# A change to a kernel

A Trainium2 kernel in raw Bass for eight cores. Each change is traced through the code before it is run; then its result is given, and at the end why.

## The inputs

From the reference program:

~~~python
D_MODEL = 1024
BATCH = 1
SEQ = 2048
DEPTH = 1
CHUNK = 64
HEAD_DIM = 64
N_HEADS_A = 8
KV_A = 2
GROUP_A = N_HEADS_A // KV_A
WINDOW = 128
WINDOW_CHUNKS = WINDOW // CHUNK
N_HEADS_B = 8
Q_BLOCK = 128
WIDTH_A = N_HEADS_A * HEAD_DIM
WIDTH_B = N_HEADS_B * HEAD_DIM
MIX_WIDTH = WIDTH_A + WIDTH_B
D_FF = ((8 * D_MODEL + 3 * 256 - 1) // (3 * 256)) * 256
SPLITS = (WIDTH_A, KV_A * HEAD_DIM, KV_A * HEAD_DIM, WIDTH_B, WIDTH_B, WIDTH_B, N_HEADS_B)
IN_COLS = sum(SPLITS)
EPS = 1e-6
ATTN_SCALE = HEAD_DIM ** -0.5
NEG_INF = -1e30
kernel_name = 'hybrid_swa_sink_fox_adaln_block'
_drawn_inputs = setup_inputs
def setup_inputs(seed: int = 0) -> dict:
    key = jax.random.key(seed)
    ks = jax.random.split(key, 16)
    nrm = jax.random.normal
    D = D_MODEL
    return {
        'x': nrm(ks[0], (BATCH, SEQ, D), jnp.float32),
        'c': nrm(ks[1], (BATCH, D), jnp.float32),
        'w_ada': nrm(ks[2], (DEPTH, D, 6 * D), jnp.float32) * D ** -0.5,
        'b_ada': 0.02 * nrm(ks[3], (DEPTH, 6 * D), jnp.float32),
        'g_norm_mix': 1.0 + 0.02 * nrm(ks[4], (DEPTH, D), jnp.float32),
        'w_in': nrm(ks[5], (DEPTH, D, IN_COLS), jnp.float32) * D ** -0.5,
        'b_forget': jax.random.uniform(ks[6], (DEPTH, N_HEADS_B), jnp.float32, 1.0, 4.0),
        'sinks': 0.5 * nrm(ks[7], (DEPTH, N_HEADS_A), jnp.float32),
        'g_grp_a': 1.0 + 0.02 * nrm(ks[8], (DEPTH, WIDTH_A), jnp.float32),
        'g_grp_b': 1.0 + 0.02 * nrm(ks[9], (DEPTH, WIDTH_B), jnp.float32),
        'w_out': nrm(ks[10], (DEPTH, MIX_WIDTH, D), jnp.float32) * MIX_WIDTH ** -0.5,
        'g_norm_ffn': 1.0 + 0.02 * nrm(ks[11], (DEPTH, D), jnp.float32),
        'w_gate_up': nrm(ks[12], (DEPTH, D, 2 * D_FF), jnp.float32) * D ** -0.5,
        'w_down': nrm(ks[13], (DEPTH, D_FF, D), jnp.float32) * D_FF ** -0.5,
        'g_final': 1.0 + 0.02 * nrm(ks[14], (D,), jnp.float32),
    }
def setup_inputs(seed=0):
    import zlib
    import numpy as np
    out = dict(_drawn_inputs(seed))
    spreads = {}
    factors = {'g_norm_mix': 4.794,
     'sinks': 8.0,
     'g_grp_a': 7.115,
     'g_grp_b': 7.728,
     'g_norm_ffn': 4.846,
     'g_final': 2.917}
    for name, (base, spread) in spreads.items():
        noise = np.random.default_rng([zlib.crc32(name.encode()), seed]).standard_normal(out[name].shape)
        drawn = base * np.exp(spread * noise) if base else spread * noise
        out[name] = __import__('jax').numpy.asarray(drawn.astype(out[name].dtype))
    for name, factor in factors.items():
        out[name] = (out[name] * factor).astype(out[name].dtype)
    return out
~~~

## The kernel

This version passes the check below. Parts that the changes do not touch are left out, as marked.

~~~python
from contextlib import ExitStack
import concourse.bass as bass
from concourse import mybir
from concourse.alu_op_type import AluOpType as ALU
F32 = mybir.dt.float32
F32R = mybir.dt.float32r
ACT = mybir.ActivationFunctionType
AXX = mybir.AxisListType.X
CORES = 8
P = 128
D = 1024
S = 2048
HD = 64
HA, KVA, HB = 8, 2, 8
GA = HA // KVA
WA, WB = HA * HD, HB * HD
DFF = 2816
EPS = 1e-6
SCALE = HD ** -0.5
INV_SCALE = 8.0
NEG = -1e30
DT = D // P
NB = S // P
FT = DFF // P
CHUNK = 64
# ... lines 26 to 30 left out
GROUP = 4 * P
HALF = 2 * P
NG = S // GROUP
NPAIR = HB // 2
WU = P + HB // 2
FW = 3 * P
KG = 3
V_BADA, V_GMIX, V_GFFN, V_GGRP = 0, 16, 24, 32
V_ROWS = 40
RAW, MISC = 3, 3
def f32(ap):
    return ap.bitcast(F32)
# ... lines 43 to 48 left out
        self.ones = self.sbuf("ones", [P, P])
# ... lines 50 to 71 left out
class Plan:
    TILES_V = 6
    def __init__(self):
        self.dense = ([("q", n) for n in range(4)] + [("ka",)] + [("va", i) for i in range(3)]
                      + [("q", 4 + n) for n in range(4)])
# ... lines 77 to 82 left out
        base = [tick["v", g, 0, 0] for g in range(NG)]
        self.base = base
        self.units = [("a", 0, j, s) for j in range(4) for s in range(2)]
        at = [tick["va", 1] + u for u in range(8)]
        for g in range(NG):
            slots = range(2) if g < NG // 2 else range(1)
            starts = ([base[g] + 8 + 2 * n for n in range(8)] if g < NG // 2 else
                      [base[g] + 9, base[g] + 11, base[g] + 15, base[g] + 17])
# ... lines 91 to 96 stand in the diff
        for u, unit in enumerate(self.units):
            self.first_piece.append(len(self.pieces))
            n = 1 if unit[0] == "a" else 2
# ... lines 100 to 128 left out
        for n, (key, slot) in enumerate(U):
            self.w_free.append(held.get(slot))
            held[slot] = last_tick(key)
        NT = max(max(c_at), len(self.dense) - 1) + 2
        extra = {n: [] for n in range(NT)}
        loads = {n: [] for n in range(NT)}
        place = 0
        for n in range(3, len(U)):
            place = max(place, self.w_free[n] + 1)
# ... lines 138 to 163 left out
        self.stats = [(0, 3)] + [(3 + 4 * g, 4) for g in range(NG)]
        for g, first in {2: 2, 3: 6, 4: base[0]}.items():
            for i in range(4):
                b = self.stats[g][0] + i
                extra[first + i].append(("sq", b))
# ... lines 169 to 176 stand in the diff
        self.gates_at = {base[g] + 6: g for g in range(NG)}
        for g in range(NG):
            extra[base[g] + 4].append(("fd", g))
            loads[base[g] + 6].append(("nf", g))
        for u, (kind, g, p, s) in enumerate(self.units):
            if kind == "b" and s == (1 if g < NG // 2 else 0):
                extra[at[u] - 1].append(("mk", u))
        self.LATE = [3, 4, 2, 5]
# ... lines 185 to 198 stand in the diff
            if kind == "b":
                when = max(when, base[g] + 6)
            loads[when].append(("bias", u))
# ... lines 202 to 221 left out
        self.acc = ["tab", "scale", "shift", ("shift_end", 0), ("shift_end", 1)]
        for item in out:
# ... lines 224 to 237 left out
        self.A = {job: n for n, job in enumerate(self.acc)}
def stage_mix(k, d, y, gate_row, ahead, base):
    nc = k.nc
    plan = Plan()
    A, NU, units, dense = plan.A, plan.NU, plan.units, plan.dense
    NACC = 3
# ... lines 244 to 246 left out
    def at(name, shape, dt=F32, offset=None):
        size = 4
        for n in shape[1:]:
            size *= n
        if offset is None:
            offset = top[0]
            top[0] = -(-(offset + size) // 32) * 32
        return nc.alloc_sbuf_tensor_at(name, shape, dt, offset=offset)
# ... lines 255 to 266 left out
    bias = [at(f"bias{s}", [P, 2, GROUP]) for s in range(3)]
# ... lines 268 to 271 left out
    prob = [at(f"prob{s}", [P, 2, GROUP]) for s in range(2)]
# ... lines 273 to 282 left out
    late = at("late_sum", [P, D], offset=a_at)
    mask = at("mask", [P, GROUP], offset=a_at + D * 4)
    halves = at("halves", [P, HD])
# ... lines 286 to 302 stand in the diff
        sc = k.banks("p_sc", 2, st)
        tp = k.banks("p_tp", 2, st)
        o = k.banks("p_o", 1, st)[0]
    one = lambda names: {n: k.sem(n) for n in names.split()}
# ... lines 307 to 313 stand in the diff
    a_view = d["w_ada"].rearrange("o (p t) n -> p (o t) n", t=DT)
    hi_jobs = [n for n, job in enumerate(plan.acc) if job[0] in ("q", "ka", "va", "v", "k")]
    HI = {n: i for i, n in enumerate(hi_jobs)}
# ... lines 317 to 319 left out
        kind, g, w, slot = plan.halves[n]
# ... lines 321 to 324 left out
        kind, g, w, slot = plan.halves[n]
# ... lines 326 to 338 left out
    def unit_width(n):
        key = plan.wunits[n][0]
# ... lines 341 to 344 left out
    def raw_src(n):
        key = plan.wunits[n][0]
# ... lines 347 to 350 left out
    def job_out(job, bank):
# ... lines 352 to 358 left out
        if job[0] == "v":
            _, g, pn, b = job
            t0 = (NPAIR * g + 2 * pn) % Plan.TILES_V
            return (bank[:, 0:4 * HD].rearrange("p (a h c) -> p a h c", a=2, c=HD),
                    v_b[:, t0:t0 + 2, b, :, 0:HD], v_b[:, t0:t0 + 2, b, :, HD:2 * HD])
# ... lines 364 to 373 stand in the diff
            eng.wait_ge(E["s_done"], max(u for u, unit in enumerate(units) if unit[0:3] == ("b", g, p)) + 1)
        if job[0] == "v":
# ... lines 376 to 382 left out
    with nc.Block() as block:
        @block.sync
        def _(sp):
            def load_x(n):
                kind, g, w, _ = plan.halves[n]
                src = d["x_halo"] if kind == "halo" else d["x_half"][0 if kind == "own" else n - 1]
# ... lines 389 to 414 left out
            def load_rstd(g):
# ... lines 416 to 423 left out
                src = d["rs_rows"][g, 0:n, :].rearrange("n p -> (n p)").partition_broadcast(P)
                sp.dma_start(rr[g % 2][:, 0:n * P], src).then_inc(rr_in[g % 2], 16)
            def load_late(n):
                v, t = divmod(n, DT)
                if n >= MISC:
                    sp.wait_ge(E["late_acc"], n - MISC + 1)
                col = plan.LATE[v] * D
                sp.dma_start(misc[n % MISC][:, :], a_view[:, t, col:col + D]).then_inc(late_in[n % MISC], 16)
            def load_bias(u):
                kind, g, j, s = units[u]
                if u >= 3:
                    sp.wait_ge(E["l_done"], u - 2)
                if kind == "a":
                    src, dst = d["band"][s, j], bias[u % 3][:, :, 0:2 * P]
                else:
                    src, dst = d["nf_rows"][g, 2 * j:2 * j + 2, :].partition_broadcast(P), bias[u % 3][:, :, :]
                    sp.wait_ge(E["nf_saved"], 16 * (g + 1))
# ... lines 441 to 447 stand in the diff
            sp.dma_start(k.ident[:, :], d["ident"]).then_inc(E["consts_in"], 16)
            for s in range(1, 5):
# ... lines 450 to 480 left out
            for item in plan.items:
# ... lines 482 to 490 left out
                    load_rstd(item[1])
                elif item[0] == "bias":
                    load_bias(item[1])
                elif item[0] == "nf":
                    g = item[1]
                    sp.wait_ge(E["nf_ready"], g + 1)
                    sp.dma_start(d["nf_rows"][g].rearrange("h (b t) -> (h b) t", t=P), nf_sb[:, :]).then_inc(E["nf_saved"], 16)
                    if g:
                        sp.wait_ge(E["masked"], 4 * g)
                    else:
                        sp.wait_ge(E["p_done"], plan.first_piece[8])
                    sp.dma_start(mask[:, :], d["masks"][g]).then_inc(E["mask_in"], 16)
                elif item[0] == "late_in":
                    load_late(item[1])
                elif item[0] == "late0" or item[0] == "late1" and item[1] < 3:
                    v = 0 if item[0] == "late0" else item[1] + 1
                    sp.wait_ge(E["late_cleared"], v + 1)
                    col = plan.LATE[v] * D
                    sp.dma_start(late[0:1, :], d["b_ada"][:, col:col + D]).then_inc(E["late_in_row"], 16)
                    if v == 0:
                        sp.wait_ge(E["sq_done"], LAST_ST)
# ... lines 512 to 517 left out
        def _(pool):
            nc.gpsimd.memset(k.eps[:, :], EPS)
            def low_w(n):
                slot, w = plan.wunits[n][1], unit_width(n)
# ... lines 522 to 532 stand in the diff
                    pool.wait_ge(x_in[n % 2], load_count(n, 2))
                    pool.wait_ge(rr_in[g % 2], load_count(g, 2))
                    nc.gpsimd.tensor_tensor(xs[n % 2][:, :, :], xs[n % 2][:, :, :],
                                            rows.unsqueeze(1).to_broadcast([P, DT, HALF]), ALU.mult).then_inc(E["t1"], 1)
                elif item[0] == "hl":
                    _, n, i = item
# ... lines 539 to 543 left out
                elif item[0] == "mk":
                    u = item[1]
                    pool.wait_ge(bias_in[u % 3], load_count(u, 3))
                    pool.wait_ge(E["mask_in"], 16 * (units[u][1] + 1))
                    nc.gpsimd.tensor_tensor(bias[u % 3][:, :, :], bias[u % 3][:, :, :],
                                            mask[:, :].unsqueeze(1).to_broadcast([P, 2, GROUP]), ALU.add).then_inc(E["masked"], 1)
# ... lines 550 to 558 left out
        def _(pe):
# ... lines 560 to 568 left out
            def rows_of_rstd(g, bank):
                c0, n = plan.stats[g]
# ... lines 571 to 573 left out
            nc.tensor.transpose(acc[0][:, 0:V_ROWS], table[:, :], k.ident[0:V_ROWS, 0:V_ROWS]).then_inc(E["job_done"], 1)
# ... lines 575 to 593 left out
            def job(tick):
# ... lines 595 to 619 left out
                elif job[0] == "v":
                    _, g, pn, b = job
                    hh, hl, n_half = group_half(g, b // 2)
                    h_ready(n_half)
                    unit = plan.wunit["v", g, pn, 0]
# ... lines 625 to 631 left out
                else:
                    _, g, p, x = job
# ... lines 634 to 661 left out
            def transposes(q):
                u, hd = plan.pieces[q]
                if units[u][0] == "a":
                    pe.wait_ge(E["e_done"], 2 * u + 2)
                    src = [prob[u % 2][:, i // 2, i % 2 * P:(i % 2 + 1) * P] for i in range(4)]
                else:
                    pe.wait_ge(E["e_done"], 2 * u + hd + 1)
                    src = [prob[u % 2][:, hd, i * P:(i + 1) * P] for i in range(4)]
# ... lines 670 to 674 left out
            def products(q):
                u, hd = plan.pieces[q]
# ... lines 677 to 687 left out
                else:
                    pe.wait_ge(E["job_free"], A["v", g, j // 2, 3] + 1)
# ... lines 690 to 694 left out
            def combine(u):
# ... lines 696 to 700 left out
                last.then_inc(E["job_done"], 1)
            def gates(g):
# ... lines 703 to 712 stand in the diff
                    columns(A["l", v, 0], late, DT)
                else:
                    for half in range(2):
                        bank = bank_of(A["l", v, half])
                        nc.tensor.matmul(bank[:, :], k.ones[:, :], late[:, half * 512:(half + 1) * 512], start=True, stop=True)\
                          .then_inc(E["job_done"], 1)
            for item in plan.items:
                if item[0] == "job":
                    job(item[1])
                elif item[0] == "rt":
                    rows_of_rstd(item[1], bank_of(A["rt", item[1]])).then_inc(E["job_done"], 1)
# ... lines 724 to 736 left out
        def _(act):
# ... lines 738 to 741 left out
            def root(g):
                c0, n = plan.stats[g]
# ... lines 744 to 753 left out
            def high_fast(n, rows=range(DT)):
                hh, _, w = h_parts(n)
# ... lines 756 to 779 left out
            for item in plan.items:
# ... lines 781 to 788 left out
                elif item[0] == "h32":
                    _, n, i = item
                    act.wait_ge(E["t1"], slow_index(n) + 1)
                    for t in range(2 * i, 2 * i + 2):
                        last = nc.scalar.activation(xs[n % 2][:, t, :], xs[n % 2][:, t, :], ACT.Identity, bias=k.mod[:, t:t + 1],
                                                    scale=k.a_mix[:, t:t + 1])
                    last.then_inc(E["h32"], 1)
                elif item[0] == "hl":
                    _, n, i = item
                    rows = slice(i * DT // 2, (i + 1) * DT // 2)
                    act.wait_ge(E["h32"], 4 * (slow_index(n) + 1))
                    act.wait_ge(E["job_done"], A[dense[plan.slot_free[n]]] + 1)
                    nc.scalar.activation(h_parts(n)[0][:, rows, :], xs[n % 2][:, rows, :], ACT.Copy).then_inc(E["h_hi_slow"], 1)
                elif item[0] == "ev":
                    n = A[dense[item[1]]]
# ... lines 804 to 810 stand in the diff
                    if q >= 2:
                        act.wait_ge(E["p_done"], q - 1)
                    nc.scalar.activation(pt[q % 2][:, :, 0, :], tp[q % 2][:, :].rearrange("p (j q) -> p j q", q=P), ACT.Copy)\
                       .then_inc(E["h_done"], 1)
                elif item[0] == "exp":
# ... lines 816 to 831 stand in the diff
                    nc.scalar.activation(lsoft[:, :, :], lsoft[:, :, :], ACT.Exp, scale=-1.0).then_inc(E["f_act"], 1)
                    act.wait_ge(E["f_act"], 3 * g + 2)
                    nc.scalar.activation(lsoft[:, :, :], lsoft[:, :, :], ACT.Ln, bias=1.0).then_inc(E["f_act"], 1)
        @block.vector
        def _(dve):
            smalls = [0]
            def small(instr):
                smalls[0] += 1
                instr.then_inc(E["small"], 1)
            def after_small():
                dve.wait_ge(E["small"], smalls[0])
            def variance(g):
                c0, n = plan.stats[g]
                dve.wait_ge(E["sq_done"], c0 + n)
                nc.vector.tensor_scalar(var[:, c0:c0 + n], ss[:, c0:c0 + n], 1.0 / D, EPS, ALU.mult, ALU.add).then_inc(E["v_set"], 1)
            def newton(g):
                c0, n = plan.stats[g]
                c = slice(c0, c0 + n)
                dve.wait_ge(E["r_set"], g + 1)
                small(nc.vector.tensor_tensor(rt[:, c], rstd[:, c], rstd[:, c], ALU.mult))
                after_small()
                small(nc.vector.tensor_tensor(rt[:, c], rt[:, c], var[:, c], ALU.mult))
                after_small()
                small(nc.vector.tensor_scalar(rt[:, c], rt[:, c], -0.5, 1.5, ALU.mult, ALU.add))
                after_small()
                nc.vector.tensor_tensor(rstd[:, c], rstd[:, c], rt[:, c], ALU.mult).then_inc(E["rs_done"], 1)
# ... lines 858 to 866 left out
            def low(n, t):
                hh, hl, w = h_parts(n)
                dve.wait_ge(E["hi_f"], n * DT + t + 1)
                nc.vector.scalar_tensor_tensor(hl[:, t, 0:w], xs[n % 2][:, t, 0:w], k.mod[:, t:t + 1], f32(hh[:, t, 0:w]),
                                               ALU.add, ALU.subtract).then_inc(E["lo_f"], 1)
            def h_fast(n, ts=range(DT)):
                for t in ts:
                    scale_rows(n, range(t, t + 1))
                    if t >= ts.start + 2:
                        low(n, t - 2)
# ... lines 877 to 883 stand in the diff
                    dve.wait_ge(E["rs_saved"], 16 * g)
                return nc.vector.tensor_copy(rs_sb[0:n, :], bank[0:n, 0:P])
            dve.wait_ge(E["c_ready"], 1)
            for s in range(N_ADA - 1):
# ... lines 888 to 892 left out
                else:
                    dve.wait_ge(E["ada_acc"], s)
                    nc.vector.scalar_tensor_tensor(acc0[:, cols], ada[s % ADA_RING][:, :], k.c_act[:, s % DT:s % DT + 1], acc0[:, cols],
                                                   ALU.mult, ALU.add).then_inc(E["ada_acc"], 1)
                if s == 1:
                    dve.wait_ge(E["job_done"], 1)
                    nc.vector.tensor_copy(k.cols[:, :], acc[0][:, 0:V_ROWS]).then_inc(E["job_free"], 1)
# ... lines 900 to 909 left out
            nc.vector.tensor_tensor(k.mod[:, DT:2 * DT], acc[A["scale"] % NACC][:, 0:DT], b_cols[:, DT:2 * DT], ALU.add)\
              .then_inc(E["job_free"], 1)
            dve.wait_ge(E["job_free"], A["scale"] + 1)
# ... lines 913 to 915 left out
            dve.wait_ge(E["job_done"], A["shift"] + 1)
            nc.vector.tensor_tensor(k.mod[:, 0:DT], acc[A["shift"] % NACC][:, 0:DT], b_cols[:, 0:DT], ALU.add).then_inc(E["job_free"], 1)
            scale_rows(0, range(DT))
            for part in range(2):
                n, cols = A["shift_end", part], slice(part * DT // 2, (part + 1) * DT // 2)
                dve.wait_ge(E["job_done"], n + 1)
                dve.wait_ge(E["job_free"], A["shift"] + 1)
                nc.vector.tensor_tensor(k.mod[:, cols], acc[n % NACC][:, cols], k.mod[:, cols], ALU.add).then_inc(E["job_free"], 1)
                dve.wait_ge(E["job_free"], n + 1)
                for t in range(cols.start, cols.stop):
# ... lines 926 to 932 stand in the diff
            def logits(u):
# ... lines 934 to 947 stand in the diff
                    dve.wait_ge(E["masked"], 1 + len([v for v in range(u) if units[v][0] == "b"
                                                      and units[v][3] == (1 if units[v][1] < NG // 2 else 0)]))
# ... lines 950 to 976 stand in the diff
                    dve.wait_ge(E["job_done"], A["c", u - 1] + 1)
                nc.vector.reduce_sum(out_t[:, :, :], o[:, :].rearrange("p (h a q) -> p h q a", h=2, a=2), AXX)\
                  .then_inc(E["r_done"], 1)
            def output(u):
                kind, g, j, s = units[u]
                n = A["c", u]
                bank = acc[n % NACC]
# ... lines 984 to 995 stand in the diff
                        last = nc.vector.tensor_scalar(y[:, s, col[hd]:col[hd] + HD], bank[:, hd * HD:(hd + 1) * HD],
                                                       inv[:, hd:hd + 1], None, ALU.mult)
                    last.then_inc(E["job_free"], 1)
# ... lines 999 to 1017 stand in the diff
                    last = nc.vector.scalar_tensor_tensor(part, part, alpha[:, u, hd:hd + 1], bank[:, hd * HD:(hd + 1) * HD],
                                                          ALU.mult, ALU.add)
                last.then_inc(E["job_free"], 1)
                if last_group:
                    dve.wait_ge(E["job_free"], n + 1)
                    for hd in range(2):
                        part = y[:, s, col[hd]:col[hd] + HD]
                        nc.vector.tensor_scalar(part, part, inv[:, hd:hd + 1], None, ALU.mult)
            def forget(g):
# ... lines 1027 to 1051 stand in the diff
                    dve.wait_ge(E["job_done"], A["rt", g] + 1)
                    keep_rows(g, acc[A["rt", g] % NACC]).then_inc(E["job_free"], 1)
                elif item[0] == "ev":
                    job = dense[item[1]]
                    n = A[job]
# ... lines 1057 to 1067 stand in the diff
                    nc.vector.tensor_sub(pt[q % 2][:, :, 1, :], tp[q % 2][:, :].rearrange("p (j q) -> p j q", q=P),
                                         f32(pt[q % 2][:, :, 0, :])).then_inc(E["lo_done"], 1)
                elif item[0] == "logits":
# ... lines 1071 to 1095 left out
                        nc.vector.tensor_copy(k.mod[:, vec * DT:(vec + 1) * DT], acc[n % NACC][:, 0:DT]).then_inc(E["job_free"], 1)
# ... lines 1097 to 1107 left out
def stage_output(k, d, y, gate_row, ahead):
    nc = k.nc
    NRAW, NSPLIT, NBANK = 3, 3, 6
    DVE_SHARE = 4
    NT = OWN // P
    HW = D // 2
    full = next(n for n in range(DFF // FW, -1, -1) if (DFF - n * FW) % (2 * P) == 0)
# ... lines 1115 to 1127 left out
    with ExitStack() as st:
# ... lines 1129 to 1141 left out
        ssq, root, inv = (k.sbuf("o_" + n, [P, 2 * NT], F32, st) for n in ("ssq", "root", "inv"))
        bank = k.banks("o_bank", NBANK, st)
# ... lines 1144 to 1155 left out
        def panel_in(n):
            kind, a, w = panels[n]
            if kind in ("gate", "up"):
                c0 = a + (DFF if kind == "up" else 0)
                return wg[:, :, c0:c0 + w], DT * w, w
            return (wo if kind == "mix" else wd)[:, a:a + w, :], w * D, D
        def part(tensor, n):
            _, size, w = panel_in(n)
# ... lines 1164 to 1169 left out
        def low_share(n, share):
# ... lines 1171 to 1173 left out
            hi, lo = parts(n)
# ... lines 1175 to 1181 left out
        with nc.Block() as block:
            @block.sync
            def _(sp):
# ... lines 1185 to 1198 left out
            def _(pe):
# ... lines 1200 to 1208 left out
                def group_transposes(e, tokens):
                    i, rows, _ = group(e)
# ... lines 1211 to 1215 left out
                def row_products(n, i, a_hi, a_lo, done, total, halves=range(2)):
                    _, t0, nt = panels[n]
# ... lines 1218 to 1380 left out
            def _(dve):
                done = [0]
                def split(upto):
                    for n in range(done[0], min(upto, NP)):
                        dve.wait_ge(w_hi_ready, n + 1)
                        lo, whole, hi = low_share(n, 0)
# ... lines 1387 to 1396 left out
                def low_y(e):
                    i, rows, _ = group(e)
# ... lines 1399 to 1417 left out
                def scaled_x(e):
                    _, rows, _ = group(e)
# ... lines 1420 to 1477 left out
def build(nc, d):
# ... lines 1479 to 1481 left out
    with ExitStack() as stack:
        k = Core(nc, stack)
        y = k.sbuf("y", [P, 2, D], F32, stack)
        base = nc.sbuf_base
# ... lines 1486 to 1492 left out
def _core_constants(core):
    import numpy as np
    own = _own(core)
    q = np.arange(P)[:, None]
# ... lines 1497 to 1505 stand in the diff
        mine = (at < P) | ((at >= P + s * CHUNK) & (at < P + (s + 1) * CHUNK))
        back = q // CHUNK - key // CHUNK
# ... lines 1508 to 1514 stand in the diff
    r = np.arange(P)
    return {"ident": np.eye(P, dtype=np.float32),
            "halves": (r[:, None] % HD == np.arange(HD)[None, :]).astype(np.float32),
            "upto": (r[:, None] <= r[None, :]).astype(np.float32)}
def _panels(w):
# ... lines 1520 to 1526 left out
    first = np.concatenate([np.arange(VB0, VB0 + 2 * P), np.arange(FG0, FG0 + HB)])
    lay = lambda c: w[:, c].reshape(DT, P, len(c)).transpose(1, 0, 2).reshape(P, DT * len(c))
    return {"w_pan": np.stack([lay(c) for c in cols]), "w_v01": np.stack([lay(first[0:WU]), lay(first[WU:])])}
def kernel(**inputs):
# ... lines 1531 to 1542 left out
    for core in range(CORES):
        own = _own(core)
# ... lines 1545 to 1559 left out
~~~

## The check

Each version is built for the chip and then run in the instruction-level simulator with its race detector on. The run must end, and the outputs must be finite and agree with the reference within bounds. A version can fail by a data race, a semaphore race, a deadlock, NaN or inf, wrong values, a read of memory that it has not written, or a refusal by the build. The simulator fills memory that was never written with NaN and refuses most reads of bytes that still belong to an earlier tile.

## Change 1, to the kernel above

~~~diff
--- before.py
+++ after.py
@@ -91,6 +91,8 @@
             self.units += [("b", g, p, s) for p in range(NPAIR) for s in slots]
             at += starts
         self.NU = len(self.units)
+        place = {unit: u for u, unit in enumerate(self.units)}
+        self.former = [place.get(("b", g - 1, p, s)) if kind == "b" else None for kind, g, p, s in self.units]
         self.s_at = at
         self.pieces, self.first_piece = [], []
         t_at, p_at, r_at, c_at = {}, {}, {}, {}
@@ -169,8 +171,9 @@
                 if b + MISC < self.stats[-1][0] + 4:
                     loads[first + i + 1].append(("st", b + MISC))
             extra[first + 4].append(("rs", g))
-        extra[0].append(("rs", 1))
-        self.rt_at = {2: 1, 8: 2, 12: 3, base[0] + 7: 4}
+            extra[first + 5].append(("nw", g))
+        extra[0] += [("rs", 1), ("nw", 1)]
+        self.rt_at = {2: 1, 9: 2, 13: 3, base[0] + 8: 4}
         for t, g in self.rt_at.items():
             loads[t].append(("rsave", g))
             loads[t + 1].append(("rload", g))
@@ -185,14 +188,14 @@
         NLATE = DT * len(self.LATE)
         self.late_sum_at = {}
         extra[base[0] + 7].append(("late0", 0))
-        for v, first in enumerate((base[0] + 9, base[1] + 3, base[2] + 8, base[3] + 2)):
+        for v, first in enumerate((base[0] + 9, base[1] + 4, base[2] + 8, base[3] + 3)):
             for i in range(DT):
                 n = v * DT + i
                 extra[first + i].append(("lp", n))
                 if n + MISC < NLATE:
                     loads[first + i + 1].append(("late_in", n + MISC))
-            self.late_sum_at[first + DT] = v
-            extra[first + DT].append(("late1", v))
+            self.late_sum_at[first + DT + 1] = v
+            extra[first + DT + 1].append(("late1", v))
         for u in range(self.NU):
             kind, g = self.units[u][0:2]
             when = at[u - 3] + 1 if u >= 3 else 0
@@ -286,17 +289,16 @@
     upto = at("upto", [P, P])
     rs_sb = at("stat_rows", [4, P])
     nf_sb = at("forget_bias", [HB * 4, P])
-    lg = at("forget", [P, HB, 4])
+    lg = at("forget", [P, HB, 7])
+    f_in = at("forget_in", [P, HB, 4])
     lsoft = at("forget_soft", [P, HB, 4])
-    before = at("forget_before", [P, HB, 4])
-    total = at("forget_total", [P, HB])
-    del8 = at("forget_step", [P, NG, HB])
+    step = at("forget_step", [P, NG, HB])
     b_f = at("b_forget", [P, HB])
-    sink8 = at("sink8", [P, NPAIR, 2])
+    sink, nsink = (at(n, [P, NPAIR, 2]) for n in ("sink", "sink_neg"))
     c_col = at("c_col", [P, DT])
     ss, var, rstd, rt = (at("stat_" + n, [P, 20]) for n in ("sum", "var", "rstd", "tmp"))
-    mx, mo, negm, diff, alpha, dn = (at("at_" + n, [P, NU, 2]) for n in ("max", "old", "neg", "diff", "alpha", "den"))
-    m_run, den_run, dtmp, rden = (at("run_" + n, [P, 2, HB]) for n in ("max", "den", "tmp", "inv"))
+    low, m_neg, diff, alpha, dn, den = (at("at_" + n, [P, NU, 2]) for n in ("low", "max_neg", "diff", "alpha", "den", "den_run"))
+    rden = at("at_inv", [P, NU, 2])
     assert top[0] <= 229368, top[0]
     with ExitStack() as st:
         acc = k.banks("p_acc", NACC, st)
@@ -307,7 +309,7 @@
     E = one("c_in consts_in c_ready ones_set ada_acc mod_ready rt_done rs_ready "
             "job_done job_hi job_free s_done l_done m_ready d_ready e_done alpha_ready t_done h_done lo_done p_done r_done "
             "w_hi w_lo small scaled hi_f lo_f t1 h32 h_hi_slow h_lo_slow sq_done v_set r_set rs_done ln_done rs_saved "
-            "f_act logit_ready g_ready nf_ready nf_saved mask_in masked late_in_row late_cleared late_acc late_saved late_ready")
+            "f_act logit_ready zero_set pool_small g_ready nf_ready nf_saved mask_in masked late_in_row late_cleared late_acc late_saved late_ready")
     ada_in, raw_in, x_in, st_in = k.sems("ada_in", ADA_RING), k.sems("raw_in", RAW), k.sems("x_in", 2), k.sems("st_in", MISC)
     bias_in, rr_in, late_in = k.sems("bias_in", 3), k.sems("rr_in", 2), k.sems("late_in", MISC)
     LAST_ST = plan.stats[-1][0] + 4
@@ -364,10 +366,15 @@
         _, g, p, x = job
         cols = slice(x * HALF, (x + 1) * HALF)
         return bank[:, 0:HALF], k_b[p % 2][:, 0, cols], k_b[p % 2][:, 1, cols]
+    M_AT, count = [], 0
+    for kind, g, _, _ in units:
+        count += kind == "a" or g > 0
+        M_AT.append(count)
     D_AT, count = [], 0
     for kind, g, _, _ in units:
-        count += kind == "a" or g > 0
+        count += kind == "b" and g > 0
         D_AT.append(count)
+    A_AT = M_AT
     def readers_done(eng, job):
         if job[0] == "k" and (job[1] or job[2] >= 2):
             g, p = (job[1], job[2] - 2) if job[2] >= 2 else (job[1] - 1, job[2] + 2)
@@ -441,7 +448,7 @@
                 sp.dma_start(dst, src).then_inc(bias_in[u % 3], 16)
             consts = [(upto[:, :], d["upto"]), (halves[:, :], d["halves"]),
                       (b_f[:, :], d["b_forget"].to_broadcast([P, HB])),
-                      (sink8[:, :, :].rearrange("p j h -> p (j h)"), d["sinks"].to_broadcast([P, HA]))]
+                      (sink[:, :, :].rearrange("p j h -> p (j h)"), d["sinks"].to_broadcast([P, HA]))]
             sp.dma_start(c_col[:, :], d["c"].rearrange("o (p t) -> p (o t)", t=DT)).then_inc(E["c_in"], 16)
             load_ada(0)
             sp.dma_start(table[:, :], d["vectors"]).then_inc(E["consts_in"], 16)
@@ -522,11 +529,37 @@
                 pool.wait_ge(E["w_hi"], n + 1)
                 nc.gpsimd.tensor_tensor(w_lo[:, slot, :, 0:w], raw_part(n), f32(w_hi[:, slot, :, 0:w]), ALU.subtract)\
                   .then_inc(E["w_lo"], 1)
+            smalls = [0]
+            def small(instr):
+                smalls[0] += 1
+                instr.then_inc(E["pool_small"], 1)
+            def after_small():
+                pool.wait_ge(E["pool_small"], smalls[0])
+            def variance(g):
+                c0, n = plan.stats[g]
+                pool.wait_ge(E["sq_done"], c0 + n)
+                nc.gpsimd.tensor_scalar(var[:, c0:c0 + n], ss[:, c0:c0 + n], 1.0 / D, EPS, ALU.mult, ALU.add).then_inc(E["v_set"], 1)
+            def newton(g):
+                c0, n = plan.stats[g]
+                c = slice(c0, c0 + n)
+                pool.wait_ge(E["v_set"], g + 1)
+                pool.wait_ge(E["r_set"], g + 1)
+                small(nc.gpsimd.tensor_tensor(rt[:, c], rstd[:, c], rstd[:, c], ALU.mult))
+                after_small()
+                small(nc.gpsimd.tensor_tensor(rt[:, c], rt[:, c], var[:, c], ALU.mult))
+                after_small()
+                small(nc.gpsimd.tensor_scalar(rt[:, c], rt[:, c], -0.5, 1.5, ALU.mult, ALU.add))
+                after_small()
+                nc.gpsimd.tensor_tensor(rstd[:, c], rstd[:, c], rt[:, c], ALU.mult).then_inc(E["rs_done"], 1)
             for n in range(3):
                 low_w(n)
             for item in plan.items:
                 if item[0] == "w":
                     low_w(item[1])
+                elif item[0] == "rs":
+                    variance(item[1])
+                elif item[0] == "nw":
+                    newton(item[1])
                 elif item[0] == "t1":
                     n = item[1]
                     rows, g = rr_part(n)
@@ -703,10 +736,12 @@
                 n = A["g", g]
                 pe.wait_ge(E["g_ready"], g + 1)
                 bank = bank_of(n)
-                flat = lg[:, :, :].rearrange("p h b -> p (h b)")
-                nc.tensor.matmul(bank[0:HB * 4, 0:P], flat, upto[:, :], start=True, stop=False)
-                nc.tensor.matmul(bank[0:HB * 4, 0:P], before[:, :, :].rearrange("p h b -> p (h b)"), k.ones[:, :], start=False, stop=True)
-                nc.tensor.matmul(bank[:, P:P + HB], k.ones[:, :], total[:, :], start=True, stop=True).then_inc(E["job_done"], 1)
+                nc.tensor.matmul(bank[0:HB * 4, 0:P], lg[:, :, 3:7], upto[:, :], start=True, stop=False)
+                for back in range(1, 4):
+                    nc.tensor.matmul(bank[0:HB * 4, 0:P], lg[:, :, 3 - back:7 - back], k.ones[:, :], start=False, stop=back == 3)
+                for b in range(4):
+                    last = nc.tensor.matmul(bank[:, P:P + HB], k.ones[:, :], lg[:, :, 3 + b], start=b == 0, stop=b == 3)
+                last.then_inc(E["job_done"], 1)
             def late_total(v):
                 pe.wait_ge(E["late_acc"], (v + 1) * DT)
                 if plan.LATE[v] in (3, 4):
@@ -804,7 +839,8 @@
                     src, hi, _ = job_out(dense[item[1]], acc[n % NACC])
                     readers_done(act, dense[item[1]])
                     act.wait_ge(E["job_done"], n + 1)
-                    nc.scalar.activation(hi, src, ACT.Copy).then_inc(E["job_hi"], 1)
+                    scale = -SCALE if dense[item[1]][0] == "q" else 1.0
+                    nc.scalar.activation(hi, src, ACT.Copy, scale=scale).then_inc(E["job_hi"], 1)
                 elif item[0] == "split":
                     q = item[1]
                     act.wait_ge(E["t_done"], q + 1)
@@ -816,16 +852,24 @@
                     u = item[1]
                     kind, g, j, s = units[u]
                     w = 2 * P if kind == "a" else GROUP
-                    act.wait_ge(E["m_ready"], u + 1)
+                    if kind == "b" and g == 0:
+                        act.wait_ge(E["l_done"], u + 1)
+                    else:
+                        act.wait_ge(E["m_ready"], M_AT[u])
                     for hd in range(2):
-                        nc.scalar.activation(prob[u % 2][:, hd, 0:w], prob[u % 2][:, hd, 0:w], ACT.Exp, bias=negm[:, u, hd:hd + 1],
-                                             scale=SCALE, accum_out=dn[:, u, hd:hd + 1]).then_inc(E["e_done"], 1)
-                    if kind == "a" or g:
+                        nc.scalar.activation(prob[u % 2][:, hd, 0:w], prob[u % 2][:, hd, 0:w], ACT.Exp, bias=m_neg[:, u, hd:hd + 1],
+                                             scale=-1.0, accum_out=dn[:, u, hd:hd + 1]).then_inc(E["e_done"], 1)
+                    if kind == "a":
+                        act.wait_ge(E["consts_in"], 16 * 6)
+                        for hd in range(2):
+                            last = nc.scalar.activation(alpha[:, u, hd:hd + 1], sink[:, j, hd:hd + 1], ACT.Exp, bias=m_neg[:, u, hd:hd + 1])
+                        last.then_inc(E["alpha_ready"], 1)
+                    elif g:
                         act.wait_ge(E["d_ready"], D_AT[u])
-                        nc.scalar.activation(alpha[:, u, :], diff[:, u, :], ACT.Exp, scale=SCALE).then_inc(E["alpha_ready"], 1)
+                        nc.scalar.activation(alpha[:, u, :], diff[:, u, :], ACT.Exp).then_inc(E["alpha_ready"], 1)
                 elif item[0] == "fa":
                     g = item[1]
-                    flat = lg[:, :, :]
+                    flat = f_in[:, :, :]
                     act.wait_ge(E["logit_ready"], 4 * (g + 1))
                     nc.scalar.activation(lsoft[:, :, :], flat, ACT.Abs).then_inc(E["f_act"], 1)
                     act.wait_ge(E["f_act"], 3 * g + 1)
@@ -877,7 +921,7 @@
                 low(n, ts.stop - 2)
                 low(n, ts.stop - 1)
             nc.vector.memset(k.ones[:, :], 1.0).then_inc(E["ones_set"], 1)
-            small(nc.vector.memset(before[:, :, 0], 0.0))
+            nc.vector.memset(lg[:, :, 0:3], 0.0).then_inc(E["zero_set"], 1)
             def keep_rows(g, bank):
                 n = plan.stats[g][1]
                 if g:
@@ -926,7 +970,7 @@
                     low(0, t)
             h_fast(1)
             dve.wait_ge(E["consts_in"], 16 * 6)
-            small(nc.vector.tensor_scalar(sink8[:, :, :], sink8[:, :, :], INV_SCALE, None, ALU.mult))
+            small(nc.vector.tensor_scalar(nsink[:, :, :], sink[:, :, :], -1.0, None, ALU.mult))
             def head_cols(u):
                 kind, g, j, s = units[u]
                 return slice(2 * j, 2 * j + 2)
@@ -934,14 +978,6 @@
                 kind, g, j, s = units[u]
                 w = 2 * P if kind == "a" else GROUP
                 hc = head_cols(u)
-                old = None
-                if kind == "a":
-                    old = sink8[:, j, :]
-                elif g:
-                    after_small()
-                    dve.wait_ge(E["job_free"], A["g", g - 1] + 1)
-                    small(nc.vector.tensor_tensor(mo[:, u, :], m_run[:, s, hc], del8[:, g - 1, hc], ALU.add))
-                    old = mo[:, u, :]
                 if u >= 2:
                     dve.wait_ge(E["t_done"], plan.first_piece[u - 1])
                 if kind == "b" and s == (1 if g < NG // 2 else 0):
@@ -950,27 +986,33 @@
                 else:
                     dve.wait_ge(bias_in[u % 3], load_count(u, 3))
                 dve.wait_ge(E["s_done"], u + 1)
+                lowest = m_neg if kind == "b" and g == 0 else low
                 for hd in range(2):
                     last = nc.vector.tensor_tensor_reduce(out=prob[u % 2][:, hd, 0:w], in0=sc[hd][:, 0:w], in1=bias[u % 3][:, hd, 0:w],
-                                                          scale=1.0, scalar=INV_SCALE * NEG * 4, op0=ALU.add, op1=ALU.max,
-                                                          accum_out=mx[:, u, hd:hd + 1])
+                                                          scale=1.0, scalar=-4 * NEG, op0=ALU.add, op1=ALU.min,
+                                                          accum_out=lowest[:, u, hd:hd + 1])
                 last.then_inc(E["l_done"], 1)
-                dve.wait_ge(E["l_done"], u + 1)
                 if kind == "a":
-                    small(nc.vector.tensor_tensor(mo[:, u, :], mx[:, u, :], old, ALU.max))
                     after_small()
-                    new = mo[:, u, :]
-                elif g == 0:
-                    new = mx[:, u, :]
-                    small(nc.vector.tensor_copy(m_run[:, s, hc], mx[:, u, :]))
-                else:
-                    after_small()
-                    small(nc.vector.tensor_tensor(m_run[:, s, hc], mx[:, u, :], old, ALU.max))
-                    after_small()
-                    new = m_run[:, s, hc]
-                nc.vector.tensor_scalar(negm[:, u, :], new, -SCALE, None, ALU.mult).then_inc(E["m_ready"], 1)
-                if old is not None:
-                    nc.vector.tensor_tensor(diff[:, u, :], old, new, ALU.subtract).then_inc(E["d_ready"], 1)
+                    dve.wait_ge(E["l_done"], u + 1)
+                    for hd in range(2):
+                        last = nc.vector.tensor_scalar(m_neg[:, u, hd:hd + 1], low[:, u, hd:hd + 1], nsink[:, j, hd:hd + 1], None, ALU.min)
+                    last.then_inc(E["m_ready"], 1)
+                elif g:
+                    v = plan.former[u]
+                    dve.wait_ge(E["job_free"], A["g", g - 1] + 1)
+                    dve.wait_ge(E["l_done"], u + 1)
+                    dve.wait_ge(E["m_ready"], M_AT[v])
+                    moved = lambda hd: step[:, g - 1, 2 * j + hd:2 * j + hd + 1]
+                    for hd in range(2):
+                        last = nc.vector.tensor_scalar(m_neg[:, u, hd:hd + 1], m_neg[:, v, hd:hd + 1], moved(hd), low[:, u, hd:hd + 1],
+                                                       ALU.add, ALU.min)
+                    last.then_inc(E["m_ready"], 1)
+                    dve.wait_ge(E["m_ready"], M_AT[u])
+                    for hd in range(2):
+                        last = nc.vector.tensor_scalar(diff[:, u, hd:hd + 1], m_neg[:, u, hd:hd + 1], m_neg[:, v, hd:hd + 1], moved(hd),
+                                                       ALU.subtract, ALU.subtract)
+                    last.then_inc(E["d_ready"], 1)
             def add_parts(u):
                 dve.wait_ge(E["p_done"], plan.first_piece[u + 1])
                 if u:
@@ -984,12 +1026,14 @@
                 hc = head_cols(u)
                 last_group = kind == "b" and g == (NG - 1 if s == 0 else NG // 2 - 1)
                 col = [(j + 4 * hd if kind == "a" else HA + 2 * j + hd) * HD for hd in range(2)]
-                inv = rden[:, s, hc]
+                inv = rden[:, u, :]
                 if kind == "a":
-                    dve.wait_ge(E["alpha_ready"], D_AT[u])
-                    small(nc.vector.tensor_tensor(dtmp[:, s, hc], dn[:, u, :], alpha[:, u, :], ALU.add))
+                    dve.wait_ge(E["alpha_ready"], A_AT[u])
+                    for hd in range(2):
+                        last = nc.vector.tensor_scalar(den[:, u, hd:hd + 1], dn[:, u, hd:hd + 1], alpha[:, u, hd:hd + 1], None, ALU.add)
+                    small(last)
                     after_small()
-                    small(nc.vector.reciprocal(inv, dtmp[:, s, hc]))
+                    small(nc.vector.reciprocal(inv, den[:, u, :]))
                     after_small()
                     dve.wait_ge(E["job_done"], n + 1)
                     for hd in range(2):
@@ -999,19 +1043,25 @@
                     return
                 both = y[:, s, col[0]:col[0] + 2 * HD]
                 if g == 0:
-                    dve.wait_ge(E["e_done"], 2 * u + 2)
-                    small(nc.vector.tensor_copy(den_run[:, s, hc], dn[:, u, :]))
                     dve.wait_ge(E["job_done"], n + 1)
                     nc.vector.tensor_copy(both, bank[:, 0:2 * HD]).then_inc(E["job_free"], 1)
                     return
-                after_small()
-                dve.wait_ge(E["alpha_ready"], D_AT[u])
-                small(nc.vector.tensor_tensor(dtmp[:, s, hc], den_run[:, s, hc], alpha[:, u, :], ALU.mult))
-                after_small()
-                small(nc.vector.tensor_tensor(den_run[:, s, hc], dtmp[:, s, hc], dn[:, u, :], ALU.add))
+                v = plan.former[u]
+                dve.wait_ge(E["alpha_ready"], A_AT[u])
+                if g == 1:
+                    dve.wait_ge(E["e_done"], 2 * v + 2)
+                    den_old = dn
+                else:
+                    after_small()
+                    den_old = den
+                for hd in range(2):
+                    last = nc.vector.tensor_scalar(den[:, u, hd:hd + 1], den_old[:, v, hd:hd + 1], alpha[:, u, hd:hd + 1],
+                                                   dn[:, u, hd:hd + 1], ALU.mult, ALU.add)
+                small(last)
                 if last_group:
                     after_small()
-                    small(nc.vector.reciprocal(inv, den_run[:, s, hc]))
+                    small(nc.vector.reciprocal(inv, den[:, u, :]))
+                    after_small()
                 dve.wait_ge(E["job_done"], n + 1)
                 for hd in range(2):
                     part = y[:, s, col[hd]:col[hd] + HD]
@@ -1027,25 +1077,19 @@
                 dve.wait_ge(E["f_act"], 3 * (g + 1))
                 if g:
                     dve.wait_ge(E["job_done"], A["g", g - 1] + 1)
-                small(nc.vector.scalar_tensor_tensor(lg[:, :, :], lg[:, :, :], 0.0, lsoft[:, :, :], ALU.min, ALU.subtract))
-                for b in range(3):
-                    after_small()
-                    small(nc.vector.tensor_tensor(before[:, :, b + 1], before[:, :, b], lg[:, :, b], ALU.add))
-                after_small()
-                nc.vector.tensor_tensor(total[:, :], before[:, :, 3], lg[:, :, 3], ALU.add).then_inc(E["g_ready"], 1)
+                dve.wait_ge(E["zero_set"], 1)
+                nc.vector.scalar_tensor_tensor(lg[:, :, 3:7], f_in[:, :, :], 0.0, lsoft[:, :, :], ALU.min, ALU.subtract)\
+                  .then_inc(E["g_ready"], 1)
             def forget_bias(g):
                 n = A["g", g]
                 bank = acc[n % NACC]
                 dve.wait_ge(E["job_done"], n + 1)
                 if g:
                     dve.wait_ge(E["nf_saved"], 16 * g)
-                nc.vector.tensor_scalar(nf_sb[:, :], bank[0:HB * 4, 0:P], -INV_SCALE, None, ALU.mult).then_inc(E["nf_ready"], 1)
-                nc.vector.tensor_scalar(del8[:, g, :], bank[:, P:P + HB], INV_SCALE, None, ALU.mult).then_inc(E["job_free"], 1)
+                nc.vector.tensor_copy(nf_sb[:, :], bank[0:HB * 4, 0:P]).then_inc(E["nf_ready"], 1)
+                nc.vector.tensor_scalar(step[:, g, :], bank[:, P:P + HB], -1.0, None, ALU.mult).then_inc(E["job_free"], 1)
             for item in plan.items:
-                if item[0] == "rs":
-                    variance(item[1])
-                    newton(item[1])
-                elif item[0] == "hf":
+                if item[0] == "hf":
                     h_fast(item[1], range(2 * item[2], 2 * item[2] + 2))
                 elif item[0] == "rt":
                     g = item[1]
@@ -1057,11 +1101,12 @@
                     src, hi, lo = job_out(job, acc[n % NACC])
                     dve.wait_ge(E["job_hi"], HI[n] + 1)
                     if job[0] == "v" and job[2] == 0:
-                        if job[3] == 0 and job[1]:
-                            dve.wait_ge(E["job_done"], A["g", job[1] - 1] + 1)
-                        nc.vector.tensor_tensor(lg[:, :, job[3]], acc[n % NACC][:, 4 * HD:4 * HD + HB], b_f[:, :], ALU.add)\
+                        nc.vector.tensor_tensor(f_in[:, :, job[3]], acc[n % NACC][:, 4 * HD:4 * HD + HB], b_f[:, :], ALU.add)\
                           .then_inc(E["logit_ready"], 1)
-                    nc.vector.tensor_sub(lo, src, f32(hi)).then_inc(E["job_free"], 1)
+                    if job[0] == "q":
+                        nc.vector.scalar_tensor_tensor(lo, src, -SCALE, f32(hi), ALU.mult, ALU.subtract).then_inc(E["job_free"], 1)
+                    else:
+                        nc.vector.tensor_sub(lo, src, f32(hi)).then_inc(E["job_free"], 1)
                 elif item[0] == "split":
                     q = item[1]
                     dve.wait_ge(E["h_done"], q + 1)
@@ -1497,9 +1542,9 @@
     masks = np.zeros((NG, P, GROUP), np.float32)
     for g in range(NG):
         key = g * GROUP + np.arange(GROUP)[None, :]
-        masks[g] = np.where(key <= own[0 if g >= NG // 2 else 1] * P + q, 0.0, INV_SCALE * NEG)
+        masks[g] = np.where(key <= own[0 if g >= NG // 2 else 1] * P + q, 0.0, -NEG)
     slopes = np.exp2(-8.0 * (np.arange(HA, dtype=np.float32) + 1.0) / HA).astype(np.float32)
-    band = np.full((2, NPAIR, P, 2, 2 * P), INV_SCALE * NEG, np.float32)
+    band = np.full((2, NPAIR, P, 2, 2 * P), -NEG, np.float32)
     for s in range(2):
         key = np.concatenate([np.arange(P), np.arange(-CHUNK, 0), np.arange(-CHUNK, 0)])[None, :]
         at = np.arange(2 * P)[None, :]
@@ -1508,7 +1553,7 @@
         seen = mine & (back >= 0) & (back <= 1) & (own[s] * P + key >= 0)
         dist = np.abs(q - key).astype(np.float32)
         for h in range(HA):
-            band[s, h % NPAIR, :, h // NPAIR] = np.where(seen, -slopes[h] * dist * np.float32(INV_SCALE), np.float32(INV_SCALE * NEG))
+            band[s, h % NPAIR, :, h // NPAIR] = np.where(seen, slopes[h] * dist, np.float32(-NEG))
     return {"masks": masks, "band": band}
 def _constants():
     import numpy as np
~~~

### Trace

1. Hunks in order.
- Plan: `former[u]`, new "nw" items, `rt_at` one tick later for g=2..4, late sums moved.
- Buffers: `lg` becomes [P,8,7], `f_in` is added, `before`/`total` go, `del8` becomes `step`, `sink`/`nsink`, per-unit `low`, `m_neg`, `den`, `rden`.
- Semaphores `zero_set`, `pool_small`.
- Counts `M_AT`, `D_AT`, `A_AT`.
- SP: `sink` as destination.
- Pool: `variance`, `newton`.
- PE: `gates`.
- ACT: q scaled by `-SCALE`, exp with `scale=-1.0`, alpha.
- DVE: logits with min, output, forget, forget_bias, f_in, q low part.
- Host: masks and band with flipped sign and without the factor 8.

2. Space. `lg` grows from 128 to 224 bytes, `f_in` adds 128, `before` and `total` free 160, and the second sink array adds 32. Units number 8+8+8+4+4 = 32, so `rden` is 256 bytes, equal to the four removed `run_` arrays (4×64). The six per-unit arrays stay six. The net is +96 bytes. The base total is left out, so it cannot be formed.

3. Is the sign algebra consistent? q·k now gives −s/8 and band gives +slope·dist, so prob holds the negative logit; `op1=ALU.min` from `-4 * NEG` = 4e30 gives −max. Exp with `scale=-1.0`, `bias=m_neg` gives exp(logit − max). Masked entries give exp(−1e30 + ...) = 0. For kind a, `min(low, -sink)` is −max(max, sink), and alpha is exp(sink + m_neg). All agree.

4. The forget path. The old bias was −8·cum; negated and without 8 it is +cum, and `tensor_copy(nf_sb, bank)` gives that. Old max moved by +total; in negative form it is m_neg[v] − total, and `step` is −total with `ALU.add`. diff = m_neg[u] − m_neg[v] − step equals old minus new. A unit wholly masked in g=1 gets low ≈ 1e30, and the min keeps the former value, so it stays finite. In g=0 key 0 is always visible.

5. `gates`. For block b, `lg[:, :, 3-back:7-back]` picks column 3−back+b, block b−back, or a zero column when negative. b=0: three zeros; b=3: blocks 2, 1, 0. With `upto` this is the running sum. Output is 32 partitions by 128. The second group, `start=b == 0`, clears the bank's bits on all quadrants by the Trainium skill's PSUM page, but the first group is already complete, and its data stay. Then b=1..3 add in columns 128..135. Strided operands of steps 7 and 1 are ordinary free-dimension patterns.

6. Who writes columns 0:3 before PE reads? `memset(lg[:, :, 0:3], 0.0).then_inc(E["zero_set"], 1)`; DVE waits `zero_set` before the instruction that raises `g_ready`, and PE waits `g_ready`. Ordered.

7. The removed wait on `A["g", g-1]` before the logit write. It guarded `lg` against PE; the write now goes to `f_in`, which PE never reads. Readers of `f_in` are ACT's Abs and DVE's forget. forget(g) waits `f_act` 3(g+1), after Abs(g), and raises `g_ready`, for which PE waits in `gates`; DVE waits for that job's `job_done` in forget_bias(g), before the v evictions of group g+1. `lg` itself is still guarded by `job_done, A["g", g-1] + 1`. lsoft: ACT's Abs(g+1) waits `logit_ready` 4(g+2), raised by DVE instructions later than forget(g) on a strict FIFO. Closed.

8. The counts. `M_AT` rises for a units and b units with g>0, exactly where `m_ready` is incremented: units 0..7 give 1..8, units 8..15 (g=0) stay at 8, unit 16 is 9. ACT waits `l_done` for g=0 instead, and `m_neg` is written by the reduce whose last half raises it. `D_AT`: unit 16 gives 1, matching `d_ready`. `alpha_ready` rises once for a and for g>0, so `A_AT = M_AT` fits.

9. Reads of a former unit. Unit 16 reads m_neg[8]; M_AT[8]=8 alone would not cover it, but `l_done, u + 1` = 17 does. For g≥2 the former's `m_ready` count covers it, and v exists because s=0 runs in all groups. diff waits `m_ready, M_AT[u]` first.

10. Denominator and y. For g=1 the old `after_small()` is gone: den_old is dn[v], written by ACT and covered by `e_done, 2 * v + 2`. For g≥2 den[v] was raised by `small`, and `after_small` stands. The reciprocal has waits on both sides. y at g=1 reads what DVE wrote for v with `job_free`; the wait `job_done, n + 1` follows, and the PE job reuses an accumulator bank of three while v lies eight units back. bank_of's own wait is left out; if it waits for the bank, the write is covered.

11. Sinks. `consts_in` 16·6 covers table, ident and four constants; ACT waits it before reading `sink`. nsink goes through `small`, and the a branch calls `after_small()`. Closed.

12. Operand legality. Two pointer scalars in one tensor_scalar are both fp32, so they share a dtype, as the VectorE page requires. The q low part reads one PSUM tensor and one SBUF tensor. The Pool work touches only SBUF, and each core reads its own partitions.

13. Statistics on Pool. variance(g) waits `sq_done`; newton waits `v_set` and `r_set` at g+1, with `pool_small` between dependent steps. "rs" precedes "nw" by one tick, so ACT's root falls between. nw ticks: g=1 at 0, g=2 at 7, g=3 at 11, g=4 at base+5; rt at 2, 9, 13, base+8, later each time. Could Pool block on a t1 that needs a row Pool has yet to make? The t1 ticks are left out; the former rload ticks 9, 13, base+8 lie after nw, so a t1 placed sensibly does too.

14. Does g=0 stay on DVE, so that `v_set` and `rs_done` have two incrementing engines? The DVE functions remain, and their call is left out. variance(1) needs `sq_done` ≥ 7; if ACT squares blocks 3..6 after root(0), the first count is DVE's. That order is in unseen lines. newton(1) waits `r_set` 2, after root(1) in the ACT item loop, following the fast halves that wait on DVE's scaling. Probably ordered, not proved.

15. Late sums. v=0 ends at base0+18 and v=1 starts at base1+4, both one later than before (17 and 3). v=1 ends at base1+13 against base2+8 (was base1+11); v=2 ends base2+17 against base3+3 (was +16 and +2). The last ends at base3+12, before the units that start at base3+15 and base3+17.

16. Weighing. No certain fault was found. The riskiest new access is unit 16's read of m_neg[8], closed by `dve.wait_ge(E["l_done"], u + 1)`. What remains is a possible semaphore race on `v_set` and a Pool ordering in unseen lines. The forecast is a pass.

Verdict before the run: it passes the check (chance of passing: 75 in 100).

### Result

The version was refused by the build.

~~~text
AssertionError: matmul: the stationary operand (lhsT) lowers to [[56, 128], [7, 8], [1, 4]], which must be a [K, M] pattern with exactly one free dimension (got 3 dims including the partition dim); slice or rearrange lhsT so its free dims merge (the compiler back end: "RHS AP can only have one free dimension")
  line 1533, in build: stage_mix(k, d, y, gate_row, ahead, base)
  line 591, in stage_mix: @block.tensor
  line 768, in _: gates(item[1])
  line 739, in gates: nc.tensor.matmul(bank[0:HB * 4, 0:P], lg[:, :, 3:7], upto[:, :], start=True, stop=False)
~~~

## Trying a fix

The build refuses the first product in `gates`. Its stationary operand `lg[:, :, 3:7]` lowers to [[56, 128], [7, 8], [1, 4]]: 128 partitions of 56 elements, 8 heads at step 7, 4 blocks at step 1. They would merge only at head step 4. Enlarging `forget` to `[P, HB, 7]` set this off, which step 5 took for ordinary; the shifted products share it. The repair needs 32 evenly spaced columns per shift. Blocks outermost, `[P, 7, HB]`, give them without the space of shifted copies. Output partitions then run block by block, so `nf_sb` is saved by one DMA per block, 64 counts a group. A second slip of the change hides behind this: in the vector block `def low(n, t)` shadows the new array `low`, so `lowest` and both later reads would subscript a function. The array needs its own name.

~~~diff
--- before.py
+++ after.py
@@ -290,7 +290,7 @@
     rs_sb = at("stat_rows", [4, P])
     nf_sb = at("forget_bias", [HB * 4, P])
-    lg = at("forget", [P, HB, 7])
-    f_in = at("forget_in", [P, HB, 4])
-    lsoft = at("forget_soft", [P, HB, 4])
+    lg = at("forget", [P, 7, HB])
+    f_in = at("forget_in", [P, 4, HB])
+    lsoft = at("forget_soft", [P, 4, HB])
     step = at("forget_step", [P, NG, HB])
     b_f = at("b_forget", [P, HB])
@@ -298,5 +298,5 @@
     c_col = at("c_col", [P, DT])
     ss, var, rstd, rt = (at("stat_" + n, [P, 20]) for n in ("sum", "var", "rstd", "tmp"))
-    low, m_neg, diff, alpha, dn, den = (at("at_" + n, [P, NU, 2]) for n in ("low", "max_neg", "diff", "alpha", "den", "den_run"))
+    low_neg, m_neg, diff, alpha, dn, den = (at("at_" + n, [P, NU, 2]) for n in ("low", "max_neg", "diff", "alpha", "den", "den_run"))
     rden = at("at_inv", [P, NU, 2])
     assert top[0] <= 229368, top[0]
@@ -445,5 +445,5 @@
                 else:
                     src, dst = d["nf_rows"][g, 2 * j:2 * j + 2, :].partition_broadcast(P), bias[u % 3][:, :, :]
-                    sp.wait_ge(E["nf_saved"], 16 * (g + 1))
+                    sp.wait_ge(E["nf_saved"], 64 * (g + 1))
                 sp.dma_start(dst, src).then_inc(bias_in[u % 3], 16)
             consts = [(upto[:, :], d["upto"]), (halves[:, :], d["halves"]),
@@ -502,5 +502,6 @@
                     g = item[1]
                     sp.wait_ge(E["nf_ready"], g + 1)
-                    sp.dma_start(d["nf_rows"][g].rearrange("h (b t) -> (h b) t", t=P), nf_sb[:, :]).then_inc(E["nf_saved"], 16)
+                    for b in range(4):
+                        sp.dma_start(d["nf_rows"][g, :, b * P:(b + 1) * P], nf_sb[b * HB:(b + 1) * HB, :]).then_inc(E["nf_saved"], 16)
                     if g:
                         sp.wait_ge(E["masked"], 4 * g)
@@ -737,9 +738,10 @@
                 pe.wait_ge(E["g_ready"], g + 1)
                 bank = bank_of(n)
-                nc.tensor.matmul(bank[0:HB * 4, 0:P], lg[:, :, 3:7], upto[:, :], start=True, stop=False)
+                flat = lg[:, :, :].rearrange("p b h -> p (b h)")
+                nc.tensor.matmul(bank[0:HB * 4, 0:P], flat[:, 3 * HB:7 * HB], upto[:, :], start=True, stop=False)
                 for back in range(1, 4):
-                    nc.tensor.matmul(bank[0:HB * 4, 0:P], lg[:, :, 3 - back:7 - back], k.ones[:, :], start=False, stop=back == 3)
+                    nc.tensor.matmul(bank[0:HB * 4, 0:P], flat[:, (3 - back) * HB:(7 - back) * HB], k.ones[:, :], start=False, stop=back == 3)
                 for b in range(4):
-                    last = nc.tensor.matmul(bank[:, P:P + HB], k.ones[:, :], lg[:, :, 3 + b], start=b == 0, stop=b == 3)
+                    last = nc.tensor.matmul(bank[:, P:P + HB], k.ones[:, :], lg[:, 3 + b, :], start=b == 0, stop=b == 3)
                 last.then_inc(E["job_done"], 1)
             def late_total(v):
@@ -922,5 +924,5 @@
                 low(n, ts.stop - 1)
             nc.vector.memset(k.ones[:, :], 1.0).then_inc(E["ones_set"], 1)
-            nc.vector.memset(lg[:, :, 0:3], 0.0).then_inc(E["zero_set"], 1)
+            nc.vector.memset(lg[:, 0:3, :], 0.0).then_inc(E["zero_set"], 1)
             def keep_rows(g, bank):
                 n = plan.stats[g][1]
@@ -987,5 +989,5 @@
                     dve.wait_ge(bias_in[u % 3], load_count(u, 3))
                 dve.wait_ge(E["s_done"], u + 1)
-                lowest = m_neg if kind == "b" and g == 0 else low
+                lowest = m_neg if kind == "b" and g == 0 else low_neg
                 for hd in range(2):
                     last = nc.vector.tensor_tensor_reduce(out=prob[u % 2][:, hd, 0:w], in0=sc[hd][:, 0:w], in1=bias[u % 3][:, hd, 0:w],
@@ -997,5 +999,5 @@
                     dve.wait_ge(E["l_done"], u + 1)
                     for hd in range(2):
-                        last = nc.vector.tensor_scalar(m_neg[:, u, hd:hd + 1], low[:, u, hd:hd + 1], nsink[:, j, hd:hd + 1], None, ALU.min)
+                        last = nc.vector.tensor_scalar(m_neg[:, u, hd:hd + 1], low_neg[:, u, hd:hd + 1], nsink[:, j, hd:hd + 1], None, ALU.min)
                     last.then_inc(E["m_ready"], 1)
                 elif g:
@@ -1006,5 +1008,5 @@
                     moved = lambda hd: step[:, g - 1, 2 * j + hd:2 * j + hd + 1]
                     for hd in range(2):
-                        last = nc.vector.tensor_scalar(m_neg[:, u, hd:hd + 1], m_neg[:, v, hd:hd + 1], moved(hd), low[:, u, hd:hd + 1],
+                        last = nc.vector.tensor_scalar(m_neg[:, u, hd:hd + 1], m_neg[:, v, hd:hd + 1], moved(hd), low_neg[:, u, hd:hd + 1],
                                                        ALU.add, ALU.min)
                     last.then_inc(E["m_ready"], 1)
@@ -1079,5 +1081,5 @@
                     dve.wait_ge(E["job_done"], A["g", g - 1] + 1)
                 dve.wait_ge(E["zero_set"], 1)
-                nc.vector.scalar_tensor_tensor(lg[:, :, 3:7], f_in[:, :, :], 0.0, lsoft[:, :, :], ALU.min, ALU.subtract)\
+                nc.vector.scalar_tensor_tensor(lg[:, 3:7, :], f_in[:, :, :], 0.0, lsoft[:, :, :], ALU.min, ALU.subtract)\
                   .then_inc(E["g_ready"], 1)
             def forget_bias(g):
@@ -1086,5 +1088,5 @@
                 dve.wait_ge(E["job_done"], n + 1)
                 if g:
-                    dve.wait_ge(E["nf_saved"], 16 * g)
+                    dve.wait_ge(E["nf_saved"], 64 * g)
                 nc.vector.tensor_copy(nf_sb[:, :], bank[0:HB * 4, 0:P]).then_inc(E["nf_ready"], 1)
                 nc.vector.tensor_scalar(step[:, g, :], bank[:, P:P + HB], -1.0, None, ALU.mult).then_inc(E["job_free"], 1)
@@ -1102,5 +1104,5 @@
                     dve.wait_ge(E["job_hi"], HI[n] + 1)
                     if job[0] == "v" and job[2] == 0:
-                        nc.vector.tensor_tensor(f_in[:, :, job[3]], acc[n % NACC][:, 4 * HD:4 * HD + HB], b_f[:, :], ALU.add)\
+                        nc.vector.tensor_tensor(f_in[:, job[3], :], acc[n % NACC][:, 4 * HD:4 * HD + HB], b_f[:, :], ALU.add)\
                           .then_inc(E["logit_ready"], 1)
                     if job[0] == "q":
~~~

Each shift is now one run of 32 columns at step 1, and the block DMAs write the same rows of `nf_rows`. No tensor grows, and both printed waits on `nf_saved` count 64 a group. The array `low_neg` no longer meets the function `low`. The risks are a left-out reader of `nf_saved` or of the old array name, and an ordering fault on `v_set` or on Pool that the refusal hid. Chance of passing: 66 in 100.

The patched version passed the check.

The run confirms that the block-outermost layout, the four DMAs a group with waits of 64 and the name `low_neg` pass together; no run tested one hunk alone, and the patched version was not run on a chip. The patch cures the faults for the check, adds no wait and keeps the whole change. It gives up the single DMA that saved `nf_sb`. The order of `v_set` between the vector block and Pool rests on left-out lines and on the passing run.

## Why change 1 failed

The message gives the rule, which holds outside the DoubleRow modes: a stationary operand lowers to exactly one free dimension. Two free dims of more than one element each merge only if the outer step equals the inner step times the inner count. Before the change `gates` passed whole `[P, HB, 4]` tiles, flattened, where 4 is 1 × 4. The second fault's rule is Python's: a name bound by `def` in the enclosing block hides an outer one, so `logits` in the vector block finds the function `low`.

On a chip. The build refuses this version, so no program exists and nothing reaches a chip.

The trace in hindsight. Step 5 went wrong: "Strided operands of steps 7 and 1 are ordinary free-dimension patterns." It traced which blocks were summed and assumed that any free pattern suits a stationary operand. Step 12, on legality, then went through the pointer scalars of `tensor_scalar`, the q low part and Pool, and never returned to the four new stationary operands.

Steps 3 and 4 read `low` in `logits` as the new per-unit array and missed that `def low(n, t):` in the vector block binds the same name. Unit 0 is of kind a, so `lowest` would have been that function there, and the build would have stopped at its subscript. No printed run shows this, since the assertion in the tensor block came first. Step 16's "No certain fault was found" therefore passes over two faults.

The printed diff held the evidence for the first. Its removed lines flattened `lg` and `before` with `rearrange("p h b -> p (h b)")`; the wider tile could no longer be flattened after slicing, and the flattening was dropped with it.

Step 13's ""rs" precedes "nw" by one tick" holds for g=2 to 4 but not for g=1: `extra[0] += [("rs", 1), ("nw", 1)]` puts both in tick 0, where Pool's `newton` depends on its wait for `r_set`. This slip did not cause the refusal.

Step 14's possible race on `v_set` is not borne out by the check: the patch touches none of those lines, and the patched version passed. The space sum of step 2 (+96 bytes) and the `M_AT` and `D_AT` counts of step 8 recount correctly.

To carry over. When a change slices a wider tile for a matmul's stationary operand (outside the DoubleRow modes), write out its [step, count] pairs and check that the free dims of more than one element merge into one: outer step equal to inner step times inner count.
